# A change to a kernel

A Trainium2 kernel in raw Bass. Each change is traced through the code before it is run; then its result is given, and at the end why.

## The inputs

From the reference program:

~~~python
D_MODEL = 2048
BATCH = 1
SEQ = 256
DEPTH = 1
CTX_LEN = 256
GRID_W = 64
N_BRANCH = 4
BRANCH_W = D_MODEL // N_BRANCH
GROUP_W = 128
N_GROUPS = BRANCH_W // GROUP_W
N_IN_SLICES = 8
IN_W = N_IN_SLICES * BRANCH_W
POOL_WINDOWS = (2, 4, 8, 16)
CHUNK = 128
CONV_W = 4
LRU_C = 8.0
NA_HEADS = N_GROUPS
NA_HEAD_DIM = GROUP_W
NA_WIN_R = 8
NA_WIN_C = 16
D_FF = -(-(8 * D_MODEL) // (3 * 256)) * 256
EPS = 1e-6
NEG_INF = -1e30
kernel_name = "hybrid_pool_sgu_rglru_natten_gated_merge"
_drawn_inputs = setup_inputs
def setup_inputs(seed: int = 0) -> dict:
    key = jax.random.key(seed)
    ks = jax.random.split(key, 32)
    f32 = jnp.float32
    D = D_MODEL
    def nrm(k, shape, std):
        return jax.random.normal(k, shape, f32) * std
    a_c = jax.random.uniform(ks[21], (DEPTH, 2, BRANCH_W), f32, 0.9, 0.999)
    a_base = a_c ** (1.0 / LRU_C)
    return {
        "x": nrm(ks[0], (BATCH, SEQ, D), 1.0),
        "c": nrm(ks[1], (BATCH, D), 1.0),
        "ctx": nrm(ks[2], (BATCH, CTX_LEN, D), 1.0),
        "c_ctx": nrm(ks[3], (D,), 1.0),
        "w_mod": nrm(ks[4], (DEPTH, D, 6 * D), 0.5 * D ** -0.5),
        "b_mod": nrm(ks[5], (DEPTH, 6 * D), 0.02),
        "g_mix": 1.0 + nrm(ks[6], (DEPTH, D), 0.02),
        "g_ffn": 1.0 + nrm(ks[7], (DEPTH, D), 0.02),
        "g_final": 1.0 + nrm(ks[8], (D,), 0.02),
        "w_in": nrm(ks[9], (DEPTH, D, IN_W), D ** -0.5),
        "w_pool": nrm(ks[10], (DEPTH, N_GROUPS, GROUP_W, GROUP_W), GROUP_W ** -0.5),
        "pool_scale": 1.0 + nrm(ks[11], (DEPTH, BRANCH_W), 0.1),
        "gmlp_ln_g": 1.0 + nrm(ks[12], (DEPTH, BRANCH_W), 0.02),
        "w_sp": nrm(ks[13], (DEPTH, N_GROUPS, CHUNK, CHUNK), CHUNK ** -0.5),
        "b_sp": 1.0 + nrm(ks[14], (DEPTH, N_GROUPS, CHUNK), 0.1),
        "conv_w": nrm(ks[15], (DEPTH, CONV_W, BRANCH_W), CONV_W ** -0.5),
        "conv_b": nrm(ks[16], (DEPTH, BRANCH_W), 0.02),
        "w_rg": nrm(ks[17], (DEPTH, 2, N_GROUPS, GROUP_W, GROUP_W), GROUP_W ** -0.5),
        "b_rg": nrm(ks[18], (DEPTH, 2, BRANCH_W), 0.1),
        "w_ig": nrm(ks[19], (DEPTH, 2, N_GROUPS, GROUP_W, GROUP_W), GROUP_W ** -0.5),
        "b_ig": nrm(ks[20], (DEPTH, 2, BRANCH_W), 0.1),
        "lru_lam": jnp.log(a_base) - jnp.log1p(-a_base),
        "rpb": nrm(ks[22], (DEPTH, NA_HEADS, 2 * NA_WIN_R - 1, 2 * NA_WIN_C - 1), 0.1),
        "w_branch": nrm(ks[23], (DEPTH, N_BRANCH, BRANCH_W, D), BRANCH_W ** -0.5),
        "w_gate": nrm(ks[24], (DEPTH, D, N_BRANCH, D), D ** -0.5),
        "w_out": nrm(ks[25], (DEPTH, D, D), D ** -0.5),
        "w_ffn_gate": nrm(ks[26], (DEPTH, D, D_FF), D ** -0.5),
        "w_ffn_up": nrm(ks[27], (DEPTH, D, D_FF), D ** -0.5),
        "w_ffn_down": nrm(ks[28], (DEPTH, D_FF, D), D_FF ** -0.5),
    }
def setup_inputs(seed=0):
    import zlib
    import numpy as np
    out = dict(_drawn_inputs(seed))
    spreads = {}
    factors = {'g_mix': 5.79,
     'g_ffn': 33.597,
     'g_final': 23.021,
     'pool_scale': 14.576,
     'gmlp_ln_g': 67.16,
     'b_sp': 14.015,
     'b_rg': 23.971,
     'b_ig': 20.673,
     'rpb': 200.0,
     'conv_b': 10.387}
    for name, (base, spread) in spreads.items():
        noise = np.random.default_rng([zlib.crc32(name.encode()), seed]).standard_normal(out[name].shape)
        drawn = base * np.exp(spread * noise) if base else spread * noise
        out[name] = __import__('jax').numpy.asarray(drawn.astype(out[name].dtype))
    for name, factor in factors.items():
        out[name] = (out[name] * factor).astype(out[name].dtype)
    return out
~~~

## The kernel

This version passes the check below. Parts that the changes do not touch are left out, as marked.

~~~python
from contextlib import ExitStack
import numpy as np
import concourse.bass as bass
from concourse import mybir
F32 = mybir.dt.float32
F32R = mybir.dt.float32r
ALU = mybir.AluOpType
ACT = mybir.ActivationFunctionType
AX_X = mybir.AxisListType.X
P = 128
D = 2048
T = 256
KT = D // P
BW = 512
# ... lines 15 to 18 left out
RING = 4
PC = 2 * BW
GRID = 64
WIN_R, WIN_C = 8, 16
POOL_WINDOWS = (2, 4, 8, 16)
PAD = 8
ZW = T + 2 * PAD
CONV = 4
LW = T + CONV
EPS = 1e-6
# ... lines 29 to 45 stand in the diff
FFN0 = OUT0 + 4 * 8
LOOP0 = FFN0 + 16
PRE0 = LOOP0 + (FC - 2) * 24
LAST0 = PRE0 + 24
ENDING = [(FC - 2, 0), (FC - 2, 1), (FC - 1, 0), (FC - 1, 1), (FC - 2, 2), (FC - 1, 2), (FC - 2, 3), (FC - 1, 3)]
S_POOL, S_U, S_V, S_LRU, S_LG, S_Q, S_K, S_VAL = range(8)
WIN_ORDER = (S_K, S_VAL, S_Q, S_LRU, S_POOL, S_V, S_U, S_LG)
PA_BMOD, PA_GMIX, PA_GFFN = 0, 96, 112
PB_PS, PB_CW, PB_CB, PB_BR, PB_BI, PB_LAM = 0, 4, 20, 24, 32, 40
PB_N = 48
# ... lines 56 to 62 left out
class Own:
    def __init__(self, eng, sem):
        self.eng, self.sem, self.n, self.i, self.per = eng, sem, 0, None, 0
    def did(self, ins):
        ins.then_inc(self.sem, 1)
        self.n += 1
        return ins
    def wait(self, back=0):
        n = self.n - back
        self.eng.wait_ge(self.sem, n if self.i is None else n + self.i * self.per)
# ... lines 73 to 79 left out
def build(nc, x, c, ctx, c_ctx, w_mod, b_mod, g_mix, g_ffn, g_final, w_in, w_pool, pool_scale,
# ... lines 81 to 83 left out
    with ctxs:
        def sb(name, shape, dt=F32):
            return ctxs.enter_context(nc.sbuf_tensor(name, shape, dt))
        def sem(name):
            return ctxs.enter_context(nc.semaphore(name))
        RAW = sb("RAW", [P, RING, PC])
        HI = sb("HI", [P, RING, PC], F32R)
        LO = sb("LO", [P, RING, PC], F32R)
        H = sb("H", [P, 2, KT, 2, T], F32R)
        HX = H[:, 1, :, :, :]
# ... lines 94 to 100 stand in the diff
        PA = sb("PA", [P, P])
        PB = sb("PB", [P, PB_N])
        MC1 = sb("MC1", [P, 2 * KT, 2])
        A1 = sb("A1", [P, KT, 2])
        MC2 = sb("MC2", [P, 4 * KT])
        A2 = sb("A2", [P, KT])
        EPSC = sb("EPSC", [P, 1])
        ST = sb("ST", [P, 64])
        LRC = sb("LRC", [P, 8, 8])
        MR = sb("MR", [P, 2, BW])
        ACCM = sb("ACCM", [P, 2, BW])
        ATT = sb("ATT", [P, 8704])
        XT = ATT[:, 0:8192].rearrange("p (s k t) -> p s k t", s=2, k=KT)
        PAROW = ATT[:, 8192:8320]
        PBROW = ATT[0:PB_N, 8320:8448]
# ... lines 116 to 119 left out
        TB = ATT[:, 5120:6656].rearrange("p (h j n) -> p h j n", h=G4, j=6)
        PT = ATT[:, 6656:8704].rearrange("p (h j t) -> p h j t", h=2, j=4)
        S4 = ATT[:, 0:4096].rearrange("p (n e) -> p n e", n=NB)
        MG = ATT[:, 4096:8192].rearrange("p (f e) -> p f e", f=4)
        LT = ATT[:, 4096:8192].rearrange("p (u a e) -> p u a e", u=2, a=4)
        ACC = ATT[:, 0:4096].rearrange("p (n e) -> p n e", n=4)
        SG = ATT[:, 4096:5120]
        TG = ATT[:, 5120:6144]
# ... lines 128 to 136 stand in the diff
        U = BR[:, 3104:4128].rearrange("p (g t) -> p g t", g=G4)
        V = BR[:, 4128:5152].rearrange("p (s n) -> p s n", s=2)
        ZP = BR[:, 5152:6240].rearrange("p (g w) -> p g w", g=G4)
        Z = BR[:, 6240:7264].rearrange("p (b e) -> p b e", b=2)
        YF = BR[:, 7264:8288].rearrange("p (g t) -> p g t", g=G4)
        PR = BR[:, 6240:8288].rearrange("p (u e) -> p u e", u=4)
        SW = BR[:, 8288:11360].rearrange("p (m n) -> p m n", m=24)
        WSPT = BR[:, 11360:11872].rearrange("p (g n) -> p g n", g=G4)
# ... lines 145 to 153 left out
        JUNK = ATT[:, 8192:8704]
        TMP = ATT[:, 7168:8192].rearrange("p (s n) -> p s n", s=2)
        DG = ATT[:, 7168:7424].rearrange("p (s n) -> p s n", s=2)
        GROW = (MR[:, 0, :], MR[:, 1, :], ACCM[:, 0, :], ACCM[:, 1, :])
        GROWS = (MR.rearrange("p s e -> p (s e)"), ACCM.rearrange("p s e -> p (s e)"))
        GFB = BR[:, 10368:12416]
        ONES = BR[:, 10240:10240 + P]
        OTOK = ATT[:, 0:4096].rearrange("p (n s e) -> p n s e", n=4, s=2)
# ... lines 162 to 176 stand in the diff
        own_a, own_v = sem("act_own"), sem("dve_own")
        S = {}
        def s(name):
            if name not in S:
                S[name] = sem(name)
            return S[name]
        def view(w):
            return w.rearrange("(q t p) n -> p q t n", t=2, p=P)
        v_mod, v_in, v_out = view(w_mod[0]), view(w_in[0]), view(w_out[0])
        v_gate = w_gate[0].rearrange("(q t p) b n -> p q t (b n)", t=2, p=P)
        v_branch = w_branch[0].rearrange("b (q t p) n -> p (b q) t n", t=2, p=P)
        v_fg, v_fu, v_fd = view(w_ffn_gate[0]), view(w_ffn_up[0]), view(w_ffn_down[0])
# ... lines 189 to 202 stand in the diff
                             view[:, q, :, bass.ds(col, BW)]).then_inc(landed[j % RING], 16)
            sp.dma_start(CROW[0:KT, :], c[0].rearrange("(a n) -> a n", n=P)).then_inc(s("crow_in"), 16)
# ... lines 205 to 218 stand in the diff
                for j in range(8):
                    piece(WIN0 + 8 * n + j, j, v_in, j, sl * BW)
            def gates(f, base):
                with sp.Fori(0, NB) as n:
                    for j in range(8):
                        piece(base + n * 8 + j, j, v_gate, j, n * D + f * BW)
            def branches(f, base):
# ... lines 226 to 237 left out
            with sp.Fori(1, FC - 1) as m:
# ... lines 239 to 241 left out
                for j in range(8):
                    sp.wait_ge(lo_done, base + 8 + j + 1)
                    sp.dma_start(RAW[:, j % RING, :].rearrange("p (t n) -> p t n", t=2),
                                 v_fd[:, bass.ds(m * 2 - 2 + j % 2, 1), :, j // 2 * BW:j // 2 * BW + BW])\
                        .then_inc(landed[j % RING], 16)
# ... lines 247 to 255 left out
            for half in range(2):
                for t in range(2):
                    sp.wait_ge(s(f"rows_done{t}"), half + 1)
# ... lines 259 to 261 left out
            for t in range(2):
                sp.wait_ge(s(f"stored{t}"), 32)
        @block.gpsimd
        def _(pool):
            rows = [(PAROW, 0, b_mod[0].rearrange("(a n) -> a n", n=P)),
# ... lines 267 to 274 left out
]
            for dst, r0, src in rows:
                n = src.shape[0]
                pool.dma_start(dst[r0:r0 + n, :], src).then_inc(s("rows_in"), 16)
# ... lines 279 to 283 left out
            pool.dma_start(toeplitz.rearrange("(r c m) -> r c m", r=NB * NDR, c=GRID),
                           RP.unsqueeze(1).to_broadcast([NB * NDR, GRID, PITCH])).then_inc(s("toeplitz_out"), 16)
# ... lines 286 to 290 left out
            pool.dma_start(LNG, gmlp_ln_g.to_broadcast([P, BW])).then_inc(s("small_in"), 16)
            pool.dma_start(BSP, b_sp.rearrange("a g n -> a (g n)").to_broadcast([P, BW])).then_inc(s("small_in"), 16)
# ... lines 293 to 300 left out
            def mod_group(g, slots, ring, landed):
                for k in range(KT):
                    pool.wait_ge(s("mod_used"), g * KT + (k + 3 - ring))
                    pool.dma_start(slots[:, k % ring, :], w_mod[0, k * P:(k + 1) * P, bass.ds(2 * D + g * BW, BW)])\
                        .then_inc(s(f"{landed}{k % ring}"), 16)
# ... lines 306 to 313 left out
                mod_group(g, MR4, 4, "mod4_landed")
            pool.wait_ge(s("mod_read"), 12)
            pool.dma_start(GFB, g_final.rearrange("(a n) -> a n", a=1).to_broadcast([P, D])).then_inc(s("gfb_in"), 16)
            pool.wait_ge(s("xm_new"), 4)
            for half in range(2):
                pool.dma_start(GROWS[half], b_mod[:, 5 * D + half * 2 * BW:5 * D + (half + 1) * 2 * BW].to_broadcast([P, 2 * BW]))\
                    .then_inc(s("bias_in"), 16)
# ... lines 321 to 339 stand in the diff
                    act.wait_ge(s("xt_act"), 8)
                    act.wait_ge(s("xt_dve"), 8)
                for k in (2 * q, 2 * q + 1):
                    i = act.activation(XT[:, 0, k, :], XT[:, 0, k, :], ACT.Identity, scale=A1[:, k, 1:2], bias=MC1[:, k, 1:2])
                i.then_inc(s("hc_float"), 1)
            def input_high(q):
# ... lines 346 to 384 stand in the diff
                if sl in (S_K, S_VAL, S_Q) and n < 2:
                    act.wait_ge(s("h_lo"), 8)
                if sl == S_K:
                    i = act.activation(KTT, ps[:, 0:4, :], ACT.Copy)
                elif sl == S_VAL:
                    i = act.activation(VAL, ps[:, 4:8, :], ACT.Copy)
                elif sl == S_Q:
# ... lines 392 to 407 left out
            def gate(f, n, b):
                act.wait_ge(used, f * BLK + (MIX0 + 8 * n + 8 + 4))
# ... lines 410 to 416 left out
            def straight(w):
                if w % 8 == 3 and 8 < w < 68:
                    evac_win(w // 8 - 1)
                if w == 18:
                    act.wait_ge(s("params"), 1)
                    own.did(act.activation(LRC[:, 0, :], PB[:, PB_LAM:PB_LAM + 8], ACT.Abs))
                    own.wait()
                    act.activation(LRC[:, 1, :], LRC[:, 0, :], ACT.Exp, scale=-1.0).then_inc(s("explam"), 1)
# ... lines 425 to 428 left out
                if w == 55:
                    act.wait_ge(s("v_stats"), 1)
                    act.activation(ST[:, 32:34], ST[:, 28:32].rearrange("p (t e) -> p t e", e=2)[:, :, 1], ACT.Sqrt,
                                   bias=EPSC[:, 0:1]).then_inc(s("v_std"), 1)
                for half, w0 in enumerate((ATT_A, ATT_B)):
                    if w == w0 + 4:
                        for u in range(4):
                            act.wait_ge(s("row_max"), 4 * half + u + 1)
                            act.activation(PR[:, u, :], ps[:, 4 + u, :], ACT.Exp, bias=ST[:, 8 + u:9 + u],
                                           accum_out=ST[:, 12 + u:13 + u]).then_inc(s("exps"), 1)
                    if w == w0 + 11:
                        for u in range(4):
# ... lines 441 to 443 left out
                            act.activation(PT[:, u // 2, :, u % 2 * P:u % 2 * P + P],
                                           ps[:, 4 + u, :].rearrange("p (j t) -> p j t", j=4), ACT.Copy).then_inc(s("pt"), 1)
                    if w == w0 + 16:
                        for hh in range(2):
                            act.wait_ge(s("att_av"), 2 * half + hh + 1)
                            act.wait_ge(s("h_last_read"), 1)
                            act.activation(Y[:, 12 + 2 * half + hh, 0, :], ps[:, 4 + 2 * hh, 0:T], ACT.Copy).then_inc(s("att_hi"), 1)
                if w == SMALL_MM + 4:
                    act.wait_ge(s("pool_mm"), 1)
                    for g in range(G4):
                        act.activation(Y[:, g, 0, :], ps[:, 4 + g // 2, g % 2 * T:g % 2 * T + T], ACT.Copy,
                                       scale=PB[:, PB_PS + g:PB_PS + g + 1]).then_inc(s("pool_hi"), 1)
                if w == SMALL_MM + 5:
                    act.wait_ge(s("sgu_float"), 1)
                    act.activation(Y[:, 4:8, 0, :], YF, ACT.Copy).then_inc(s("sgu_hi"), 1)
                if w == 70:
                    act.wait_ge(s("gelu_arg"), 1)
                    act.activation(S4[:, 3, :], S4[:, 3, :], ACT.Sigmoid, scale=2.0 * (2.0 / np.pi) ** 0.5).then_inc(s("gelu_sig"), 1)
                for g in range(G4):
                    if w == LRU_AT[g] + 4:
                        for d in range(2):
# ... lines 465 to 470 left out
                            col = d * 4 + g
                            act.activation(LT[:, d, 0, :], ps[:, 4 + 2 * d, :], ACT.Sigmoid, bias=PB[:, PB_BR + col:PB_BR + col + 1]).then_inc(s("lru_r"), 1)
                            act.activation(LT[:, d, 1, :], ps[:, 5 + 2 * d, :], ACT.Sigmoid, bias=PB[:, PB_BI + col:PB_BI + col + 1]).then_inc(s("lru_i"), 1)
                    if w == LRU_AT[g] + 5:
                        for d in range(2):
                            n = 2 * g + d
                            col = d * 4 + g
# ... lines 478 to 506 left out
            def square(n):
                act.wait_ge(s("xm_new"), n + 1)
                for t in range(2):
                    if n or t:
                        act.wait_ge(s("sq"), 2 * n + t)
                    act.activation(JUNK, XM[:, t, n * BW:(n + 1) * BW], ACT.Square,
                                   accum_out=ST[:, 16 + 4 * t + n:17 + 4 * t + n]).then_inc(s("sq"), 1)
            def x_columns(n):
                act.wait_ge(s("xm_turned"), n + 1)
                act.activation(XMT[:, 4 * n:4 * n + 4, :].rearrange("p k t -> p (k t)"),
                               pair(4 + 2 * (n % 2)).rearrange("p b e -> p (b e)"), ACT.Copy).then_inc(s("xmt_set"), 1)
# ... lines 518 to 535 left out
            act.activation(ST[:, 24:26], ST[:, 24:26], ACT.Sqrt, bias=EPSC[:, 0:1], scale=1.0 / D).then_inc(s("rms2"), 1)
            for q in range(8):
# ... lines 538 to 544 left out
                act.activation(HX[:, 2 * q:2 * q + 2, 0, :], flat(b), ACT.Copy).then_inc(s("h2_hi"), 1)
                high(FFN0 // 4, q + 2)
            def ffn_gate(m, last):
                act.wait_ge(used, last + 1 + 4)
# ... lines 549 to 553 left out
            def hidden_high(m, hid=HID):
                act.wait_ge(s("hid_turned"), m + 1)
                act.activation(hid[:, :, 0, :], pair(2).rearrange("p b (k t) -> p (b k) t", k=2), ACT.Copy).then_inc(s("hid_hi"), 1)
# ... lines 557 to 576 left out
            for i in range(8):
# ... lines 578 to 580 left out
                act.activation(JUNK, XM[:, i % 2, i // 2 * BW:(i // 2 + 1) * BW], ACT.Square,
                               accum_out=ST[:, i % 2 * 4 + i // 2:i % 2 * 4 + i // 2 + 1]).then_inc(s("sqf"), 1)
            act.activation(ST[:, 63:64], EPSC[:, 0:1], ACT.Sqrt)
            act.wait_ge(s("sum_f"), 1)
            act.activation(ST[:, 10:12], ST[:, 8:10], ACT.Sqrt, bias=EPSC[:, 0:1], scale=1.0 / D).then_inc(s("rms3"), 1)
            act.wait_ge(s("rstd3"), 1)
            act.wait_ge(s("y_new"), 4)
            for half in range(2):
                o = OTOK[:, 2 * half:2 * half + 2, 0, :]
                act.activation(o, o, ACT.Copy, scale=ST[:, 10:11]).then_inc(s("rows_done0"), 1)
        @block.vector
# ... lines 592 to 600 stand in the diff
            dve.memset(EPSC[:, :], EPS).then_inc(lo_done, 1)
            dve.memset(ST[:, 57:58], 0.0).then_inc(lo_done, 1)
            dve.memset(ST[:, 55:56], 0.0).then_inc(s("mod_used"), 1)
            dve.memset(ST[:, 56:57], 0.0).then_inc(s("mod_used"), 1)
# ... lines 605 to 629 stand in the diff
                    dve.wait_ge(s("xt_dve"), 8)
                for k in (2 * q, 2 * q + 1):
                    i = ts(XT[:, 1, k, :], XT[:, 1, k, :], A1[:, k, 0:1], MC1[:, k, 0:1], ALU.mult, ALU.add)
                i.then_inc(s("h_float"), 1)
            def input_low(q):
# ... lines 635 to 672 stand in the diff
            own.did(dve.memset(ZP[:, :, 0:PAD], 0.0))
            own.did(dve.memset(ZP[:, :, PAD + T:ZW], 0.0))
            def split_low(hi_sem, n, lo, src, hi_ap, done):
                dve.wait_ge(s(hi_sem), n)
                tt(lo, src, hi_ap, ALU.subtract).then_inc(s(done), 1)
            def mod_tile(g, k, acc):
                if isinstance(g, int) and g < EARLY:
                    src = MR[:, k % 2, :]
                    dve.wait_ge(s(f"mod_landed{k % 2}"), g * (KT // 2 * 16) + 16 * (k // 2 + 1))
                else:
                    src = MR4[:, k % 4, :]
                    dve.wait_ge(s(f"mod4_landed{k % 4}"), g * (KT // 4 * 16) + 16 * (k // 4 + 1 - EARLY * KT // 4))
                if k:
                    dve.wait_ge(s("mod_used"), g * KT + (k + 2))
# ... lines 687 to 690 left out
            def mod_columns(g, bank):
# ... lines 692 to 695 left out
                tt(sums, sums, PA[:, bass.ds(g * 4 + 32, 4)], ALU.add).then_inc(s("mod_read"), 1)
            def straight(w):
# ... lines 698 to 701 left out
                if w == 20:
                    dve.wait_ge(s("explam"), 1)
                    own.did(ts(LRC[:, 2, :], LRC[:, 1, :], 2.0, None, ALU.add)); own.wait()
                    own.did(dve.reciprocal(LRC[:, 2, :], LRC[:, 2, :])); own.wait()
                    own.did(tt(LRC[:, 2, :], LRC[:, 2, :], LRC[:, 1, :], ALU.mult)); own.wait()
                    own.did(tt(LRC[:, 3, :], LRC[:, 2, :], LRC[:, 2, :], ALU.mult)); own.wait()
                    own.did(ts(LRC[:, 4, :], LRC[:, 3, :], 1.0 / 17, 1.0 / 15, ALU.mult, ALU.add)); own.wait()
                    for d in (13, 11, 9, 7, 5, 3, 1):
                        own.did(tt(LRC[:, 4, :], LRC[:, 4, :], LRC[:, 3, :], ALU.mult)); own.wait()
                        own.did(ts(LRC[:, 4, :], LRC[:, 4, :], 1.0 / d, None, ALU.add)); own.wait()
                    own.did(stt(LRC[:, 4, :], LRC[:, 4, :], 2.0, LRC[:, 2, :], ALU.mult, ALU.mult)); own.wait()
                    own.did(ts(LRC[:, 5, :], PB[:, PB_LAM:PB_LAM + 8], -1.0, 0.0, ALU.mult, ALU.max)); own.wait()
                    own.did(tt(LRC[:, 5, :], LRC[:, 5, :], LRC[:, 4, :], ALU.add)); own.wait()
                    own.did(ts(LRC[:, 6, :], LRC[:, 5, :], 4.0, None, ALU.mult))
                    own.did(ts(LRC[:, 7, :], LRC[:, 5, :], -8.0, None, ALU.mult))
                if w == 26:
                    dve.wait_ge(s("tb_in"), 16 * 8)
                    tt(TB.rearrange("p h j n -> p (h j) n"), TB.rearrange("p h j n -> p (h j) n"),
                       CST[:, CST_MASK:CST_MASK + GRID].unsqueeze(1).to_broadcast([P, 24, GRID]), ALU.add).then_inc(s("tb"), 1)
                for half, w0 in enumerate((ATT_A, ATT_B)):
                    if w == w0 + 4:
                        for u in range(4):
                            dve.wait_ge(s("scores"), 4 * half + u + 1)
                            dve.reduce_max(ST[:, 8 + u:9 + u], ps[:, 4 + u, :], AX_X, negate=True).then_inc(s("row_max"), 1)
                    if w == w0 + 6:
# ... lines 727 to 730 left out
                        for u in range(4):
                            ts(PR[:, u, :], PR[:, u, :], ST[:, 12 + u:13 + u], None, ALU.mult).then_inc(s("probs"), 1)
# ... lines 733 to 745 left out
                if w == 56:
                    dve.wait_ge(s("v_std"), 1)
                    own.did(dve.reciprocal(ST[:, 32:34], ST[:, 32:34])); own.wait()
# ... lines 749 to 1036 left out
            dve.reciprocal(ST[:, 10:12], ST[:, 10:12]).then_inc(s("rstd3"), 1)
            dve.wait_ge(s("rstd3"), 1)
            dve.wait_ge(s("y_new"), 4)
            for half in range(2):
                o = OTOK[:, 2 * half:2 * half + 2, 1, :]
                ts(o, o, ST[:, 11:12], None, ALU.mult).then_inc(s("rows_done1"), 1)
        @block.tensor
        def _(pe):
            mm = pe.matmul
            def turn(o, src, start=True):
                n = src.shape[0]
                return mm(o, src, IDENT[0:n, 0:n], start=start, stop=True, is_transpose=True, skip_group_check=True)
            def rows3(o, wh, wl, xh, xl, first, last):
                mm(o, wh, xh, start=first, stop=False, skip_group_check=True)
                mm(o, wh, xl, start=False, stop=False, skip_group_check=True)
                return mm(o, wl, xh, start=False, stop=last, skip_group_check=True)
            def ready(p):
                pe.wait_ge(lo_done, p + 1 + 4)
            def weights(j, t, f):
                a = slice(t * BW + f * P, t * BW + f * P + P)
                return HI[:, j % RING, a], LO[:, j % RING, a]
            def piece(p, j, moving, outs, k0, first, last):
                ready(p)
                for t in range(2):
                    xh, xl = moving(k0 + t)
                    for f in range(4):
                        o, opens = outs(f)
                        i = rows3(o, *weights(j, t, f), xh, xl, first and t == 0 and opens, last and t == 1)
                i.then_inc(used, 1)
            def piece_rows(p, j, lhs, outs, k0, first, last):
# ... lines 1067 to 1074 left out
                i.then_inc(used, 1)
            def halves(b):
                return lambda f: (ps[:, b + f // 2, f % 2 * T:f % 2 * T + T], f % 2 == 0)
            def banks(b):
                return lambda f: (ps[:, b + f, :], True)
            def both(k):
                return H[:, :, k, 0, :], H[:, :, k, 1, :]
            def only_x(k):
                return HX[:, k, 0, :], HX[:, k, 1, :]
            def turned_tokens(k, q):
                a = slice(q % 2 * P, q % 2 * P + P)
                return H[:, q // 2, k, 0, a], H[:, q // 2, k, 1, a]
            pe.wait_ge(s("cst_in"), 16)
            pe.wait_ge(s("crow_in"), 32)
# ... lines 1089 to 1143 stand in the diff
                    i = turn(ps[:, bank, k * P:(k + 1) * P], acc[:, k * P:(k + 1) * P], start=k == 0)
                i.then_inc(s("mod_turned"), 1)
            def straight(w):
                if w in (44, 60):
                    g = (w - 44) // 16
                    pe.wait_ge(s("win_read"), (5, 7)[g])
                    mod_turn(g, ACCM[:, g % 2, :], 0)
                if w in (47, 63):
# ... lines 1152 to 1157 left out
                for half, w0 in enumerate((ATT_A, ATT_B)):
                    if w == w0:
# ... lines 1160 to 1164 left out
                        for u in range(4):
# ... lines 1166 to 1168 left out
                            mm(o[:, T:2 * T], IDENT, TB[:, h, 2 - 2 * t:6 - 2 * t, :], start=False, stop=True,
                               skip_group_check=True).then_inc(s("scores"), 1)
# ... lines 1171 to 1210 left out
            for n, sl in enumerate(WIN_ORDER):
                if n == 0:
                    continue
                if n == 1:
                    pe.wait_ge(s("mrow"), 8)
# ... lines 1216 to 1219 left out
                for j in range(8):
                    p = WIN0 + 8 * n + j
                    k0, first, last = 2 * j, j == 0, j == 7
# ... lines 1223 to 1373 left out
def shape_constants():
    cst = np.zeros((P, CST_N), np.float32)
    cst[:, 0:P] = np.eye(P)
    col = np.arange(GRID)
# ... lines 1378 to 1383 left out
def kernel(**inputs):
# ... lines 1385 to 1389 left out
    for name, a in [(n, inputs[n]) for n in _INS] + [("cst", cst), ("rc", rc)]:
        a = np.ascontiguousarray(a)
        arrays[f"in_{name}"] = a
        args.append(nc.dram_tensor(f"in_{name}", a.shape, mybir.dt.from_np(a.dtype), kind="ExternalInput").ap())
    args.append(nc.dram_tensor("out_0", (1, T, D), F32, kind="ExternalOutput").ap())
# ... lines 1395 to 1397 left out
~~~

## The check

Each version is built for the chip and then run in the instruction-level simulator with its race detector on. The run must end, and the outputs must be finite and agree with the reference within bounds. A version can fail by a data race, a semaphore race, a deadlock, NaN or inf, wrong values, a read of memory that it has not written, or a refusal by the build. The simulator fills memory that was never written with NaN and refuses most reads of bytes that still belong to an earlier tile.

## Change 1, to the kernel above

~~~diff
--- before.py
+++ after.py
@@ -29,17 +29,15 @@
 MASKED = -1e30
 NDR = 7
 PITCH = 128
-START = [("mod", q, j) for q in range(2) for j in range(16)]
-for _i in range(4):
-    START += [("keys", _i // 2, _i % 2)] + [("mod", 2 + _i // 2, _i % 2 * 8 + j) for j in range(8)]
-START += [("keys", q, j) for q in (2, 3) for j in range(2)]
-STARTED = len(START)
-START_RING = 8
-WHOLE = {p for p, (kind, q, j) in enumerate(START) if kind == "mod" and q < 2 and j % 8 in (2, 4, 6)}
-MOD_TURN = [23, START.index(("mod", 1, 15)) + 4, START.index(("mod", 2, 15)) + 4, STARTED - 4]
-def after_turn(q, steps):
-    return STARTED - 1 if q == 3 else MOD_TURN[q] + 3 + steps
-WIN0 = STARTED - 8
+START = [("mod", 0, j) for j in range(16)]
+for _q in range(3):
+    for _j in range(16):
+        if _j in (1, 5):
+            START.append(("keys", _q, _j // 5))
+        START.append(("mod", _q + 1, _j))
+START += [("keys", 3, 0), ("keys", 3, 1)]
+MOD_RING = 7
+WIN0 = 0
 MIX0 = WIN0 + 8 * 8
 BLK = NB * 8 + NB * 2
 OUT0 = MIX0 + 4 * BLK
@@ -94,7 +92,6 @@
         Y = H[:, 0, :, :, :]
         HID = H[:, 0, 0:G4, :, :]
         HIDL = H[:, 0, G4:2 * G4, :, :]
-        SC = sb("SC", [P, KT, 4], F32R)
         SCF = sb("SCF", [P, 2, KT])
         CST = sb("CST", [P, CST_N])
         IDENT = CST[:, 0:P]
@@ -128,9 +125,11 @@
         HD = ATT[:, 6144:7168]
         BR = sb("BR", [P, 12896])
         XTOK = BR[:, 0:8192].rearrange("p (s n) -> p s n", s=4)
-        MROW = BR[0:4, 8192:9216]
-        RAWX = BR[:, 10240:12288].rearrange("p (s e) -> p s e", s=2)
-        CROW = BR[0:2 * KT, 12288:12416]
+        MROW = BR[:, 8192:9216]
+        RAWX = BR[:, 9216:12288].rearrange("p (s e) -> p s e", s=3)
+        CROW = BR[0:2 * KT, 8192:8320]
+        SCP = BR[:, 12288:12800].rearrange("p (k n) -> p k n", k=KT)
+        PICK = BR[:, 12800:12802]
         LP = BR[:, 0:2080].rearrange("p (g s w) -> p g s w", g=G4, s=2)
         LG = BR[:, 2080:3104]
         RC = BR[:, 2080:3104].rearrange("p (g t) -> p g t", g=G4)
@@ -162,15 +161,16 @@
         ps = ctxs.enter_context(nc.psum_tensor("ps", [P, 8, BW], F32))
         def pair(b):
             return ps[:, b:b + 2, :]
-        def raw_first(p):
-            r = p % START_RING
-            extra = (RAWX[:, 0, :], RAWX[:, 1, :], MR.rearrange("p s e -> p (s e)"), ACCM.rearrange("p s e -> p (s e)"))
-            return RAW[:, r, :] if r < RING else extra[r - RING]
+        def mod_raw(p):
+            slot = p % MOD_RING
+            extra = (MR.rearrange("p s e -> p (s e)"), ACCM.rearrange("p s e -> p (s e)"), RAW[:, 2, :], RAW[:, 3, :])
+            return RAWX[:, slot, :] if slot < 3 else extra[slot - 3]
         def flat(ap):
             return ap.rearrange("p (b e) -> p b e", b=2)
         toeplitz = nc.dram_tensor("toeplitz_rows", [NB * NDR * GRID * PITCH], F32, kind="Internal").ap()
         landed = [sem(f"piece_landed{s}") for s in range(RING)]
-        landed_first = [sem(f"first_landed{s}") for s in range(START_RING)]
+        mod1_landed = [sem(f"mod1_landed{s}") for s in range(MOD_RING)]
+        keys_landed = [sem(f"keys_landed{s}") for s in range(2)]
         hi_done = sem("hi_done")
         lo_done = sem("lo_done")
         used = sem("piece_used")
@@ -189,14 +189,16 @@
         block = ctxs.enter_context(nc.Block())
         @block.sync
         def _(sp):
-            def first_piece(p, view, q, col):
-                last = p - START_RING
-                if last in WHOLE:
-                    sp.wait_ge(used, last + 1 + 4)
-                elif last >= 0:
-                    sp.wait_ge(lo_done, last + 1 + 4)
-                sp.dma_start(raw_first(p).rearrange("p (t n) -> p t n", t=2),
-                             view[:, q, :, col:col + BW]).then_inc(landed_first[p % START_RING], 16)
+            def mod_piece(p, view, q, col):
+                if p >= MOD_RING:
+                    sp.wait_ge(s("mod1_used"), p - MOD_RING + 1)
+                sp.dma_start(mod_raw(p).rearrange("p (t n) -> p t n", t=2),
+                             view[:, q, :, col:col + BW]).then_inc(mod1_landed[p % MOD_RING], 16)
+            def key_piece(p):
+                if p >= 2:
+                    sp.wait_ge(lo_done, p - 2 + 1 + 4)
+                sp.dma_start(RAW[:, p % 2, :].rearrange("p (t n) -> p t n", t=2),
+                             v_in[:, p, :, S_K * BW:(S_K + 1) * BW]).then_inc(keys_landed[p % 2], 16)
             def piece(p, j, view, q, col):
                 sp.wait_ge(lo_done, p + 1)
                 sp.dma_start(RAW[:, j % RING, :].rearrange("p (t n) -> p t n", t=2),
@@ -205,14 +207,15 @@
             sp.dma_start(CROW[KT:2 * KT, :], c_ctx.rearrange("(a n) -> a n", n=P)).then_inc(s("crow_in"), 16)
             sp.dma_start(CST[:, :], cst).then_inc(s("cst_in"), 16)
             tokens = (ctx[0, 0:P, :], ctx[0, P:T, :], x[0, 0:P, :], x[0, P:T, :])
-            for p, (kind, q, j) in enumerate(START):
+            for k in range(4):
+                sp.dma_start(XTOK[:, k, :], tokens[k]).then_inc(s(f"tokens{k}"), 16)
+            for kind, q, j in START:
                 if kind == "mod":
-                    first_piece(p, v_mod, j % 8, j // 8 * D + q * BW)
+                    mod_piece(16 * q + j, v_mod, j % 8, (1 - j // 8) * D + q * BW)
                 else:
-                    first_piece(p, v_in, 2 * q + j, S_K * BW)
-                if p in (3, 5, 7, 9):
-                    k = (p - 3) // 2
-                    sp.dma_start(XTOK[:, k, :], tokens[k]).then_inc(s(f"tokens{k}"), 16)
+                    key_piece(2 * q + j)
+            sp.wait_ge(s("mod1_used"), 64)
+            sp.wait_ge(lo_done, 8 + 4)
             for n, sl in enumerate(WIN_ORDER):
                 if n == 0:
                     continue
@@ -321,19 +324,17 @@
         @block.scalar
         def _(act):
             own = Own(act, own_a)
-            def first_high(p):
-                act.wait_ge(landed_first[p % START_RING], 16 * (p // START_RING + 1))
+            def key_high(p):
+                act.wait_ge(keys_landed[p % 2], 16 * (p // 2 + 1))
                 act.wait_ge(used, p + 1)
-                act.activation(HI[:, p % RING, :], raw_first(p), ACT.Copy).then_inc(hi_done, 2 if p + 1 in WHOLE else 1)
+                act.activation(HI[:, p % RING, :], RAW[:, p % 2, :], ACT.Copy).then_inc(hi_done, 1)
             def high(base4, j):
-                act.wait_ge(landed[j % RING], base4 * 16 + 16 * (j // 4 + 1 - STARTED // RING))
+                act.wait_ge(landed[j % RING], base4 * 16 + 16 * (j // 4 + 1 - 8 // RING))
                 act.wait_ge(used, base4 * 4 + j + 1)
                 act.activation(HI[:, j % RING, :], RAW[:, j % RING, :], ACT.Copy).then_inc(hi_done, 1)
             act.wait_ge(s("consts_set"), 1)
             act.wait_ge(s("c_turned"), 1)
             act.activation(ST[:, 16:48], ps[:, 6, 0:2 * KT], ACT.Sigmoid).then_inc(s("sigc"), 1)
-            act.wait_ge(s("siluc"), 1)
-            act.activation(SC[:, :, 0:2], SCF[:, :, :].rearrange("p w k -> p k w"), ACT.Copy).then_inc(s("sc_hi"), 1)
             def input_context(q):
                 act.wait_ge(s("mod1_ready"), q // 2 + 1)
                 if q == 0:
@@ -346,39 +347,27 @@
                 act.wait_ge(s("hc_float"), q + 1)
                 act.wait_ge(s("h_float"), q + 1)
                 act.activation(H[:, :, 2 * q:2 * q + 2, 0, :], XT[:, :, 2 * q:2 * q + 2, :], ACT.Copy).then_inc(s("h_hi"), 1)
-            def start(p):
-                if p in (7, 9, 11, 13):
-                    k = (p - 7) // 2
-                    act.wait_ge(s(f"tokens{k}"), 16)
-                    act.activation(ATT[:, k * D:(k + 1) * D], XTOK[:, k, :], ACT.Square, accum_out=ST[:, k:k + 1])\
-                        .then_inc(s("ssq"), 1)
-                if p == 13:
-                    act.wait_ge(s("ssq"), 4)
-                    act.activation(ST[:, 4:8], ST[:, 0:4], ACT.Sqrt, bias=EPSC[:, 0:1], scale=1.0 / D).then_inc(s("rms"), 1)
-                if 20 <= p < 28:
-                    b = 2 * (p - 20)
-                    act.wait_ge(s("x_turned"), b + 1)
-                    act.activation(XT[:, b // 8, b % 4 * 4:b % 4 * 4 + 4, b // 4 % 2 * P:b // 4 % 2 * P + P],
-                                   ps[:, b % 4, :].rearrange("p (k t) -> p k t", k=4), ACT.Copy).then_inc(s("xt_act"), 1)
-                for q in range(4):
-                    for part in range(2):
-                        done = START.index(("mod", q, 8 * part + 7))
-                        if p == done + 4:
-                            act.wait_ge(used, done + 1 + 4)
-                            if q:
-                                act.wait_ge(s("mod1_turned"), q)
-                            act.activation(MROW[:, part * BW:(part + 1) * BW], ps[0:4, 4 + part, :], ACT.Copy)\
-                                .then_inc(s("mrow"), 1)
-                for q in range(4):
-                    for t in range(2):
-                        if p == after_turn(q, 2 + t):
-                            input_context(2 * q + t)
-                        if p == after_turn(q, 3 + t):
-                            input_high(2 * q + t)
-            for p in range(STARTED):
-                if p not in WHOLE:
-                    first_high(p)
-                start(p)
+            for k in range(4):
+                act.wait_ge(s(f"tokens{k}"), 16)
+                act.activation(ATT[:, k * D:(k + 1) * D], XTOK[:, k, :], ACT.Square, accum_out=ST[:, k:k + 1])\
+                    .then_inc(s("ssq"), 1)
+            act.wait_ge(s("ssq"), 4)
+            act.activation(ST[:, 4:8], ST[:, 0:4], ACT.Sqrt, bias=EPSC[:, 0:1], scale=1.0 / D).then_inc(s("rms"), 1)
+            for b in range(0, 16, 2):
+                act.wait_ge(s("x_turned"), b + 1)
+                act.activation(XT[:, b // 8, b % 4 * 4:b % 4 * 4 + 4, b // 4 % 2 * P:b // 4 % 2 * P + P],
+                               ps[:, b % 4, :].rearrange("p (k t) -> p k t", k=4), ACT.Copy).then_inc(s("xt_act"), 1)
+            for q in range(4):
+                for part in range(2):
+                    act.wait_ge(s("mod1_used"), 16 * q + 8 * part + 8)
+                    if q:
+                        act.wait_ge(s("mod1_turned"), 2 * q - 1 + part)
+                    act.activation(MROW[:, part * BW:(part + 1) * BW], ps[:, 4 + part, :], ACT.Copy).then_inc(s("mrow"), 1)
+                for t in range(2):
+                    input_context(2 * q + t)
+                    input_high(2 * q + t)
+                for t in range(2):
+                    key_high(2 * q + t)
             def evac_win(n):
                 act.wait_ge(used, WIN0 + 8 * n + 8 + 4)
                 sl = WIN_ORDER[n]
@@ -592,9 +581,9 @@
         def _(dve):
             own = Own(dve, own_v)
             tt, ts, stt = dve.tensor_tensor, dve.tensor_scalar, dve.scalar_tensor_tensor
-            def first_low(p):
+            def key_low(p):
                 dve.wait_ge(hi_done, p + 1)
-                tt(LO[:, p % RING, :], raw_first(p), HI[:, p % RING, :], ALU.subtract).then_inc(lo_done, 2 if p + 1 in WHOLE else 1)
+                tt(LO[:, p % RING, :], RAW[:, p % 2, :], HI[:, p % RING, :], ALU.subtract).then_inc(lo_done, 1)
             def low(p, j):
                 dve.wait_ge(hi_done, p + 1)
                 tt(LO[:, j % RING, :], RAW[:, j % RING, :], HI[:, j % RING, :], ALU.subtract).then_inc(lo_done, 1)
@@ -605,25 +594,30 @@
             dve.memset(ST[:, 48:49], 0.0).then_inc(lo_done, 1)
             dve.memset(ST[:, 49:50], 0.0).then_inc(lo_done, 1)
             dve.memset(RP, 0.0).then_inc(s("rp_zero"), 1)
+            own.did(dve.memset(SCP, 0.0)); own.wait()
+            dve.wait_ge(s("cst_in"), 16)
+            own.did(dve.reduce_sum(PICK, IDENT.rearrange("p (g j) -> p j g", g=4)[:, 0:2, :], AX_X)); own.wait()
             dve.wait_ge(lo_done, 4)
             dve.memset(ST[:, 50:51], 0.0).then_inc(s("consts_set"), 1)
             dve.wait_ge(s("sigc"), 1)
             tt(SCF[:, :, :], ps[:, 6, 0:2 * KT].rearrange("p (w k) -> p w k", w=2),
                ST[:, 16:48].rearrange("p (w k) -> p w k", w=2), ALU.mult).then_inc(s("siluc"), 1)
             dve.wait_ge(s("siluc"), 1)
-            dve.wait_ge(s("sc_hi"), 1)
-            tt(SC[:, :, 2:4], SCF[:, :, :].rearrange("p w k -> p k w"), SC[:, :, 0:2], ALU.subtract).then_inc(s("sc_lo"), 1)
-            def mod1_columns(q):
-                dve.wait_ge(s("mod1_turned"), q + 1)
-                rows = ps[:, 7, 0:32].rearrange("p (g k w) -> p g k w", g=2, w=4)
-                mc = MC1.rearrange("p (g k) w -> p g k w", g=2)[:, :, 4 * q:4 * q + 4, :]
-                bias = PA[:, PA_BMOD:PA_BMOD + 32].rearrange("p (g k) -> p g k", g=2)[:, :, 4 * q:4 * q + 4]
-                own.did(tt(mc, rows[:, :, :, 0:2], bias.unsqueeze(3).to_broadcast([P, 2, 4, 2]), ALU.add)); own.wait()
-                own.did(tt(mc, rows[:, :, :, 2:4], mc, ALU.add)); own.wait()
-                stt(A1[:, 4 * q:4 * q + 4, :], MC1[:, KT + 4 * q:KT + 4 * q + 4, :], 1.0,
-                    PA[:, PA_GMIX + 4 * q:PA_GMIX + 4 * q + 4].unsqueeze(2).to_broadcast([P, 4, 2]), ALU.add, ALU.mult)\
-                    .then_inc(s("mod1_ready"), 1)
-                dve.wait_ge(s("mod1_ready"), q + 1)
+            dve.tensor_copy(SCP[:, :, 0:2], SCF[:, :, :].rearrange("p w k -> p k w")).then_inc(s("sc_set"), 1)
+            def mod1_columns(q, part):
+                dve.wait_ge(s("mod1_turned"), 2 * q + part + 1)
+                rows = ps[:, 7, 64 + 16 * q + 8 * part:72 + 16 * q + 8 * part].rearrange("p (k w) -> p k w", w=2)
+                k0 = (1 - part) * KT + 4 * q
+                bias = PA[:, PA_BMOD + k0:PA_BMOD + k0 + 4]
+                i = tt(MC1[:, k0:k0 + 4, :], rows, bias.unsqueeze(2).to_broadcast([P, 4, 2]), ALU.add)
+                if part == 0:
+                    own.did(i); own.wait()
+                    own.did(stt(A1[:, 4 * q:4 * q + 4, :], MC1[:, k0:k0 + 4, :], 1.0,
+                                PA[:, PA_GMIX + 4 * q:PA_GMIX + 4 * q + 4].unsqueeze(2).to_broadcast([P, 4, 2]), ALU.add, ALU.mult))
+                    own.wait()
+                else:
+                    i.then_inc(s("mod1_ready"), 1)
+                    dve.wait_ge(s("mod1_ready"), q + 1)
             def input_float(q):
                 if q == 0:
                     dve.wait_ge(s("xt_act"), 8)
@@ -635,38 +629,28 @@
                 dve.wait_ge(s("h_hi"), q + 1)
                 tt(H[:, :, 2 * q:2 * q + 2, 1, :], XT[:, :, 2 * q:2 * q + 2, :], H[:, :, 2 * q:2 * q + 2, 0, :],
                    ALU.subtract).then_inc(s("h_lo"), 1)
-            def start(p):
-                if p == 13:
-                    dve.wait_ge(s("params_turned"), 1)
-                    own.did(dve.tensor_copy(PA[:, :], ps[:, 6, 0:P]))
-                    own.did(dve.tensor_copy(PB[:, :], ps[:, 7, 0:PB_N]))
-                    own.wait()
-                    dve.memset(ST[:, 51:52], 0.0).then_inc(s("params"), 1)
-                if p == 14:
-                    dve.wait_ge(s("rms"), 1)
-                    own.did(dve.reciprocal(ST[:, 4:8], ST[:, 4:8]))
-                    own.wait()
-                if 14 <= p < 18:
-                    k = p - 14
-                    ts(XTOK[:, k, :], XTOK[:, k, :], ST[:, 4 + k:5 + k], None, ALU.mult).then_inc(s("rows_scaled"), 1)
-                if 20 <= p < 28:
-                    b = 2 * (p - 20) + 1
-                    dve.wait_ge(s("x_turned"), b + 1)
-                    dve.tensor_copy(XT[:, b // 8, b % 4 * 4:b % 4 * 4 + 4, b // 4 % 2 * P:b // 4 % 2 * P + P],
-                                    ps[:, b % 4, :].rearrange("p (k t) -> p k t", k=4)).then_inc(s("xt_dve"), 1)
-                for q in range(4):
-                    if p == after_turn(q, 1):
-                        mod1_columns(q)
-                    for t in range(2):
-                        if p == after_turn(q, 2 + t):
-                            input_float(2 * q + t)
-                    for t in range(2):
-                        if p == after_turn(q, 4 + t):
-                            input_low(2 * q + t)
-            for p in range(STARTED):
-                if p not in WHOLE:
-                    first_low(p)
-                start(p)
+            dve.wait_ge(s("rms"), 1)
+            own.did(dve.reciprocal(ST[:, 4:8], ST[:, 4:8])); own.wait()
+            for k in range(4):
+                ts(XTOK[:, k, :], XTOK[:, k, :], ST[:, 4 + k:5 + k], None, ALU.mult).then_inc(s("rows_scaled"), 1)
+            for b in range(1, 16, 2):
+                dve.wait_ge(s("x_turned"), b + 1)
+                dve.tensor_copy(XT[:, b // 8, b % 4 * 4:b % 4 * 4 + 4, b // 4 % 2 * P:b // 4 % 2 * P + P],
+                                ps[:, b % 4, :].rearrange("p (k t) -> p k t", k=4)).then_inc(s("xt_dve"), 1)
+            dve.wait_ge(s("params_turned"), 1)
+            own.did(dve.tensor_copy(PA[:, :], ps[:, 6, 0:P]))
+            own.did(dve.tensor_copy(PB[:, :], ps[:, 7, 0:PB_N]))
+            own.wait()
+            dve.memset(ST[:, 51:52], 0.0).then_inc(s("params"), 1)
+            for q in range(4):
+                for part in range(2):
+                    mod1_columns(q, part)
+                for t in range(2):
+                    input_float(2 * q + t)
+                for t in range(2):
+                    input_low(2 * q + t)
+                for t in range(2):
+                    key_low(2 * q + t)
             dve.memset(ST[:, 52:53], 0.0).then_inc(s("h_free"), 1)
             own.did(dve.memset(LP[:, :, :, 0:2], 0.0))
             own.did(dve.memset(LP[:, :, :, 2 + T:LW], 0.0))
@@ -1089,55 +1073,73 @@
             turn(ps[:, 6, 0:2 * KT], CROW).then_inc(s("c_turned"), 1)
             for b in range(4):
                 turn(ps[:, b, 0:P], IDENT).then_inc(used, 1)
-            def start(p):
-                if p == 9:
-                    pe.wait_ge(s("rows_in"), 16 * 9)
-                    pe.wait_ge(s("siluc"), 1)
-                    turn(ps[:, 6, 0:P], PAROW)
-                    turn(ps[:, 7, 0:PB_N], PBROW).then_inc(s("params_turned"), 1)
-                if 16 <= p < 24:
-                    i = p - 16
-                    for b in (2 * i, 2 * i + 1):
-                        pe.wait_ge(s("rows_scaled"), b // 4 + 1)
-                        if i >= 2:
-                            pe.wait_ge(s("xt_dve" if b % 2 else "xt_act"), i - 1)
-                        for k in range(4):
-                            kk = b % 4 * 4 + k
-                            m = turn(ps[:, b % 4, k * P:k * P + P], XTOK[:, b // 4, kk * P:kk * P + P], start=k == 0)
-                        m.then_inc(s("x_turned"), 1)
-                if p in MOD_TURN:
-                    q = MOD_TURN.index(p)
-                    pe.wait_ge(s("mrow"), 2 * q + 2)
-                    if q == 0:
-                        pe.wait_ge(s("params"), 1)
-                    if q:
-                        pe.wait_ge(s("h_float"), 2 * q - 1)
-                    for k in range(8):
-                        m = turn(ps[:, 7, 4 * k:4 * k + 4], MROW[:, k * P:(k + 1) * P], start=k == 0)
-                    m.then_inc(s("mod1_turned"), 1)
-            for p, (kind, q, j) in enumerate(START):
-                if kind == "keys":
-                    pe.wait_ge(s("h_lo"), 2 * q + j + 1)
-                    piece(p, p, both, banks(0), 4 * q + 2 * j, q + j == 0, q + j == 4)
-                    start(p)
-                    continue
-                if p == 0:
-                    pe.wait_ge(s("sc_lo"), 1)
-                if q and j % 8 == 0:
-                    pe.wait_ge(s("mrow"), 2 * q - 1 + j // 8)
-                if p in WHOLE:
-                    pe.wait_ge(landed_first[p % START_RING], 16 * (p // START_RING + 1))
-                    for t in range(2):
-                        i = mm(ps[0:2, 4 + j // 8, :], SCF[:, :, 2 * (j % 8) + t], raw_first(p)[:, t * BW:(t + 1) * BW],
-                               start=False, stop=False, skip_group_check=True)
-                else:
+            def params_turn():
+                pe.wait_ge(s("rows_in"), 16 * 9)
+                pe.wait_ge(s("siluc"), 1)
+                turn(ps[:, 6, 0:P], PAROW)
+                turn(ps[:, 7, 0:PB_N], PBROW).then_inc(s("params_turned"), 1)
+            def rows_turn(b):
+                pe.wait_ge(s("rows_scaled"), b // 4 + 1)
+                if b >= 4:
+                    pe.wait_ge(s("xt_dve" if b % 2 else "xt_act"), b // 2 - 1)
+                for k in range(4):
+                    kk = b % 4 * 4 + k
+                    m = turn(ps[:, b % 4, k * P:k * P + P], XTOK[:, b // 4, kk * P:kk * P + P], start=k == 0)
+                m.then_inc(s("x_turned"), 1)
+            def mod_pair(q, i):
+                part, p = i // 4, 16 * q + 2 * i
+                for p1 in (p, p + 1):
+                    pe.wait_ge(mod1_landed[p1 % MOD_RING], 16 * (p1 // MOD_RING + 1))
+                if q and i % 4 == 0:
+                    pe.wait_ge(s("mrow"), 2 * q - 1 + part)
+                for g in range(4):
+                    k = 4 * (i % 4) + g
+                    m = mm(ps[32 * g:32 * g + 32, 4 + part, :], SCP[:, k, :], mod_raw(p + g // 2)[:, g % 2 * BW:(g % 2 + 1) * BW],
+                           start=i % 4 == 0, stop=i % 4 == 3, skip_group_check=True, tile_position=(0, 32 * g))
+                m.then_inc(s("mod1_used"), 2)
+            def mod1_turn(q, part):
+                pe.wait_ge(s("mrow"), 2 * q + part + 1)
+                pe.wait_ge(s("params"), 1)
+                for k in range(4):
+                    c = 64 + 16 * q + 8 * part + 2 * k
+                    m = mm(ps[:, 7, c:c + 2], MROW[:, part * BW + k * P:part * BW + (k + 1) * P], PICK,
+                           start=True, stop=True, skip_group_check=True)
+                m.then_inc(s("mod1_turned"), 1)
+            def keys(q):
+                for j in range(2):
+                    p, k0 = 2 * q + j, 4 * q + 2 * j
+                    pe.wait_ge(s("h_lo"), p + 1)
                     ready(p)
                     for t in range(2):
-                        for w, part in enumerate((HI, LO)):
-                            i = mm(ps[0:4, 4 + j // 8, :], SC[:, 2 * (j % 8) + t, :], part[:, p % RING, t * BW:(t + 1) * BW],
-                                   start=j % 8 + t + w == 0, stop=j % 8 + t + w == 9, skip_group_check=True)
-                i.then_inc(used, 1)
-                start(p)
+                        for f in range(4):
+                            i = rows3(ps[:, f, :], *weights(p, t, f), *both(k0 + t), p + t == 0, p == 7 and t == 1)
+                            if t == 1 and f == 3:
+                                i.then_inc(used, 1)
+                            yield
+            pe.wait_ge(s("sc_set"), 1)
+            for i in range(8):
+                mod_pair(0, i)
+                if 1 <= i < 5:
+                    for b in range(4):
+                        rows_turn(4 * (i - 1) + b)
+                if i == 5:
+                    params_turn()
+                if i == 6:
+                    mod1_turn(0, 0)
+            for q in range(1, 4):
+                work = keys(q - 1)
+                for i in range(8):
+                    mod_pair(q, i)
+                    if i == 0:
+                        mod1_turn(q - 1, 1)
+                    if i == 5:
+                        mod1_turn(q, 0)
+                    for _ in range(3 * (2 <= i < 7)):
+                        next(work)
+                next(work)
+            mod1_turn(3, 1)
+            for _ in keys(3):
+                pass
             def mod_turn(g, acc, bank):
                 pe.wait_ge(s("mod_used"), g * KT + (KT + 2))
                 for k in range(4):
~~~

### Trace

1. Hunks in order.
- Constants: START becomes 64 mod pieces with key pieces interleaved. MOD_RING = 7, WIN0 = 0. SC goes.
- Buffers: MROW is now `BR[:, 8192:9216]`, RAWX has three slots (9216:12288), CROW moves to 8192:8320 and SCP takes 12288:12800. PICK takes 12800:12802. `mod_raw` is RAWX x3, MR, ACCM, RAW 2, RAW 3.
- Semaphores: `mod1_landed`, `keys_landed`, `mod1_used`, `sc_set`. `mod1_turned` now counts 8.
- SP: `mod_piece`, `key_piece`, and two waits before the windows.
- ACT: `key_high`, and MROW from all 128 rows of banks 4 and 5.
- DVE: SCP, PICK, and `mod1_columns(q, part)` on bank 7.
- PE: column-tiled `mod_pair`, `mod1_turn` into bank 7 columns 64 and up, and a `keys` generator.

2. Arithmetic. Pair i of group q takes pieces 16q+2i and 16q+2i+1. Piece j holds row tiles 2(j%8) and 2(j%8)+1. With `k = 4 * (i % 4) + g`, g = 0,1 select the first piece and g = 2,3 the second, so weights and SCP agree. i = 0: k = 0..3. i = 3: k = 12..15. i = 7, part 1: again 12..15. Part 0 loads column D + 512q, the scale, and `k0 = (1 - part) * KT + 4 * q` files it at 16+4q, which A1 reads. PICK[p, j] is 1 where p%32 == j, so the product with MROW adds the four quadrants. Columns 2..31 of SCP are zero by memset, so the other rows contribute nothing. Values agree.

3. Are the four column groups legal in one bank? Each writes 32 partitions at 32g with its own `start`. The Trainium skill's PSUM page gives the cleared region as bank x quadrant and lets column tiles share a bank on disjoint partitions. All 128 rows are written before ACT's MROW copy, so nothing unwritten is read.

4. Mod ring. p = 7 waits `mod1_used` 1; pair 0 posts 2. p = 16 waits 10, reached when pair 4 posts. p = 63 waits 57, reached at 58. One load per slot is in flight, and the wait `16 * (p1 // MOD_RING + 1)` matches: piece 16 is slot 2, third load, 48. No ring fault.

5. Keys. `used` starts at 4 from the turns and `lo_done` at 4 from the memsets. Key p waits `lo_done >= p + 3`, meaning key p-2 was lowered: p = 2 needs 5, p = 7 needs 10. `key_high(4)` waits used 5, so piece 0 is read. Before window 1, SP waits `mod1_used` 64 and `lo_done` 12, so RAW 0..3 are free. In `high`, base4 is 2 for n = 1, so j = 0 gives 2*16 + 16*(1-2) = 16, the first landing. Counts hold.

6. Can it lock up? Key 2 stands before mod(2,1) and needs key 0 lowered. That needs `mod1_turn(0, 1)`, issued after pair (1,0), whose pieces 16 and 17 come earlier on SP. In q = 1, `keys(0)` begins at i = 2, after that turn. `mod1_turn(1, 0)` at i = 5 needs mrow 3, and ACT gets there after key_high(1), whose piece precedes mod(1,5). Key 4 needs key 2, hence turn (1,1) at q = 2, i = 0, reached with mod(2,1) loaded. `keys` yields 16 times: 15 inside, one after. No cycle in the printed lines.

7. Buffer aliasing. CROW shares bytes with MROW, but ACT waits `c_turned` before any MROW write. SCP is zeroed, `own.wait()` is passed, then it is filled; PE waits `sc_set`, which also follows PICK's completed wait. MROW part 0 of q waits `mod1_turned` 2q-1, part 1 waits 2q, so the old halves have been read. The pool's guards on MR, LNG and BSP are in lines left out; no verdict rests on them.

8. Banks 4 and 5. `mod_pair(q, 0)` waits mrow 2q-1 and `mod_pair(q, 4)` waits 2q: the old bank has been copied. Banks 0 to 3 keep the old `xt_act`/`xt_dve` waits, and keys follow `h_lo`.

9. Bank 7, against PB. DVE copies `ps[:, 7, 0:PB_N]`; `mod1_turn` waits `params`. Ordered.

10. Bank 7, between turns. Does DVE finish reading one turn before PE writes the next? From (q-1,1) to (q,0): PE waits mrow 2q+1; ACT reaches it after `input_context(2*(q-1))`, which waits `mod1_ready` q, posted by `mod1_columns(q-1, 1)`. That pair is ordered.

11. From (q,0) to (q,1): `mod1_turn(q, 1)` waits `mrow` 2q+2. ACT's part 1 copy waits `mod1_used` 16q+16 and, for q > 0, `mod1_turned` 2q. Neither comes from DVE's `mod1_columns(q, 0)`. For q = 0: turn (0,0) follows pair 6; then pair 7, pair (1,0) with mrow 1 and landings, then turn (0,1). `params` was met earlier, on DVE before the columns. Part 0's reading `tt` posts only `own.did(i)`, a semaphore that only DVE's own wait is seen to use.

12. Does a later group close it? For q = 1, PE has waited for `keys(0)`, whose last `lo_done` is DVE's key_low(1), just before `mod1_columns(1, 0)`; it does not cover it. q = 3 is the same: `keys(2)` reaches key_low(5), before `mod1_columns(3, 0)`. The removed code had `pe.wait_ge(s("h_float"), 2 * q - 1)` before each later turn, and one read per turn.

13. Do the columns save it? Part 0 of q = 0 is columns 64:72, part 1 is 72:80; bytes are disjoint. Both are bank 7 on all four quadrants. The PSUM page says a TensorE write and a VectorE read of one bank x quadrant collide even at disjoint columns, and asks for semaphores by bank. DMA-paced pairs lie between, so a real overlap in time is unlikely, but no wait excludes it.

14. Weighing. Values, counts, rings and progress hold in the printed lines. The one fault found is DVE's part 0 read of bank 7 against PE's part 1 turn, four times, with nothing ordering them. A detector that judges by bank and by ordering would report it; one that judges by bytes or by simulated overlap would likely let it through. The forecast is a data race on PSUM bank 7, with real room for a pass.

Verdict before the run: it fails with a data race (chance of passing: 45 in 100).

### Result

The version failed with a data race.

~~~text
PsumBankConflict: PSUM bank conflict (core 0): PE WRITE(ps) and the earlier DVE READ(ps) both use PSUM bank 7, partitions 0-31, and nothing orders them: the earlier instruction is DVE instruction #29 and engine PE is only synchronized with DVE instructions through #28.
Prior Instruction I-2753 : DVE TensorTensor wait:S[mod1_turned]>=1 out=[dt.float32@MC1_set+32:[[64, 128], [1, 8]]] in=[dt.float32@ps_set+3648:[[4096, 128], [1, 8]], dt.float32@PA_set+16:[[128, 128], [1, 4], [0, 2]]] op=AluOpType.add  update:S[dve_own]++1
Current Instruction I-4949 :  PE Matmult wait:S[params]>=1 out=[dt.float32@ps_set+3656:[[4096, 128], [1, 2]]] in=[dt.float32@BR_set+12800:[[12896, 128], [1, 2]], dt.float32@BR_set+8704:[[12896, 128], [1, 128]]] start_tensor_calc=True stop_tensor_calc=True tile_size=(128, 128) tile_position=(0, 0) 
~~~

## Trying a fix

Steps 11 to 13 of the trace found this: DVE #29 reads ps+3648, bank 7 column 64, in `mod1_columns(0, 0)`; I-4949 writes ps+3656, column 72, in `mod1_turn(0, 1)`. Its `params` wait reaches only DVE #28. All four part 1 turns need that read's completion.

~~~diff
--- before.py
+++ after.py
@@ -612,5 +612,6 @@
                 i = tt(MC1[:, k0:k0 + 4, :], rows, bias.unsqueeze(2).to_broadcast([P, 4, 2]), ALU.add)
                 if part == 0:
-                    own.did(i); own.wait()
+                    i.then_inc(s("mod1_part0"), 1)
+                    dve.wait_ge(s("mod1_part0"), q + 1)
                     own.did(stt(A1[:, 4 * q:4 * q + 4, :], MC1[:, k0:k0 + 4, :], 1.0,
                                 PA[:, PA_GMIX + 4 * q:PA_GMIX + 4 * q + 4].unsqueeze(2).to_broadcast([P, 4, 2]), ALU.add, ALU.mult))
@@ -1100,4 +1101,6 @@
             def mod1_turn(q, part):
                 pe.wait_ge(s("mrow"), 2 * q + part + 1)
+                if part:
+                    pe.wait_ge(s("mod1_part0"), q + 1)
                 pe.wait_ge(s("params"), 1)
                 for k in range(4):
~~~

The new count rises when DVE's part 0 read completes, and PE waits for q + 1 before each part 1 turn. DVE reaches that read after `key_low(2 * q - 1)`, whose inputs come from work PE issued earlier, so no cycle appears. Own counts drop by four but are tracked by `n`. The reverse turns stay ordered through `mod1_ready` and `mrow`. The remaining risk is a second fault in left-out lines, such as Pool's reuse of RAWX, MR or ACCM. Chance of passing: 80 in 100.

The patched version passed the check.

The run confirms that the one new semaphore leaves no conflict the check reports, and that the own counts and the order of waits hold; the patched version was not run on a chip. It cures the fault: PE waits only before part 1 turns, since part 0 turns were ordered already. It gives up a part 1 turn written while DVE still reads part 0. The guess about Pool's left-out lines brought no failure. One sentence of the try is loose: `key_low` reads SP's load and ACT's copy, and it is the waits before those that rest on what PE issued earlier; for q = 0 no `key_low` stands before the read.

## Why change 1 failed

The rule is in the message: same bank and partitions, nothing ordering them. Before the change, the `h_float` wait stood before each later turn.

A run on a chip could go wrong: the Trainium skill's PSUM page has a TensorE write beside a VectorE read of one bank and quadrant raise an error and mostly return wrong data, disjoint columns included, if they overlap in time. The pairs between may usually keep them apart.

The trace in hindsight. The forecast was right. Step 11 decided it: the part 1 turn takes its order from ACT, and the part 0 read posts only `own.did(i)`.

Step 12 is false in "one read per turn": the removed `mod1_columns` read `rows` twice, as `rows[:, :, :, 0:2]` and `rows[:, :, :, 2:4]`. Its `h_float` wait is quoted rightly and did cover both reads.

Step 5's `base4` of 2 rests on a call not printed. The result settles step 14's doubt: the detector goes by bank and ordering, not bytes. Of step 14's "four times", the failing run shows the q = 0 case; the patched version orders all four, so the other three were not seen to fail.

To carry over. When a change splits one PSUM write-and-read round into several within one bank and quadrant, check that each later TensorE write waits, directly or through another engine, on VectorE's or ScalarE's read of the previous round, even where the columns are disjoint.
